# A change to a kernel

A Trainium2 kernel in raw Bass. Each change is traced through the code before it is run; then its result is given, and at the end why.

## The inputs

From the reference program:

~~~python
D_MODEL = 1024
BATCH = 1
SEQ = 1024
DEPTH = 2
N_HEADS = 16
HEAD_DIM = 64
ROPE_THETA = 10000.0
RMS_EPS = 1e-6
NEG_INF = -1e30
BIG = 1e30
NSA_KV_GROUPS = 2
CMP_BLOCK = 32
CMP_STRIDE = 16
CMP_HIDDEN = 256
SEL_BLOCK = 64
SEL_TOP_N = 16
WINDOW = 512
NSA_Q_BLOCK = 32
DSA_KV_RANK = 256
IDX_HEADS = 8
IDX_DIM = 64
DSA_TOP_K_MAX = 256
DSA_Q_BLOCK = 128
D_FF = 2816
CONV_WIDTH = 3
NSA_Q_W = N_HEADS * HEAD_DIM
NSA_KV_W = NSA_KV_GROUPS * HEAD_DIM
NSA_IN_W = NSA_Q_W + 6 * NSA_KV_W + 3 * N_HEADS
DSA_IN_W = N_HEADS * HEAD_DIM + DSA_KV_RANK + IDX_HEADS * IDX_DIM + IDX_DIM + IDX_HEADS
N_NSA = (DEPTH + 1) // 2
N_DSA = DEPTH // 2
kernel_name = "hybrid_nsa_dsa_convffn_trunk"
_drawn_inputs = setup_inputs
def setup_inputs(seed: int = 0) -> dict:
    key = jax.random.key(seed)
    ks = jax.random.split(key, 20)
    dh = HEAD_DIM
    def nrm(k, shape, scale):
        return jax.random.normal(k, shape, dtype=jnp.float32) * scale
    return {
        "x": nrm(ks[0], (BATCH, SEQ, D_MODEL), 1.0),
        "norm_g": 1.0 + nrm(ks[1], (DEPTH, 4, D_MODEL), 0.02),
        "nsa_w_in": nrm(ks[2], (N_NSA, D_MODEL, NSA_IN_W), D_MODEL ** -0.5),
        "nsa_cmp_pe_k": nrm(ks[3], (N_NSA, CMP_BLOCK, dh), 0.1),
        "nsa_cmp_w1_k": nrm(ks[4], (N_NSA, CMP_BLOCK * dh, CMP_HIDDEN), (CMP_BLOCK * dh) ** -0.5),
        "nsa_cmp_w2_k": nrm(ks[5], (N_NSA, CMP_HIDDEN, dh), CMP_HIDDEN ** -0.5),
        "nsa_cmp_pe_v": nrm(ks[6], (N_NSA, CMP_BLOCK, dh), 0.1),
        "nsa_cmp_w1_v": nrm(ks[7], (N_NSA, CMP_BLOCK * dh, CMP_HIDDEN), (CMP_BLOCK * dh) ** -0.5),
        "nsa_cmp_w2_v": nrm(ks[8], (N_NSA, CMP_HIDDEN, dh), CMP_HIDDEN ** -0.5),
        "nsa_w_out": nrm(ks[9], (N_NSA, N_HEADS * dh, D_MODEL), (N_HEADS * dh) ** -0.5),
        "dsa_w_in": nrm(ks[10], (N_DSA, D_MODEL, DSA_IN_W), D_MODEL ** -0.5),
        "dsa_kv_norm": 1.0 + nrm(ks[11], (N_DSA, DSA_KV_RANK), 0.02),
        "dsa_w_uk": nrm(ks[12], (N_DSA, DSA_KV_RANK, dh), DSA_KV_RANK ** -0.5),
        "dsa_w_uv": nrm(ks[13], (N_DSA, DSA_KV_RANK, dh), DSA_KV_RANK ** -0.5),
        "dsa_w_out": nrm(ks[14], (N_DSA, N_HEADS * dh, D_MODEL), (N_HEADS * dh) ** -0.5),
        "ffn_w_up": nrm(ks[15], (DEPTH, D_MODEL, 2 * D_FF), D_MODEL ** -0.5),
        "ffn_conv_w": nrm(ks[16], (DEPTH, CONV_WIDTH, 2 * D_FF), CONV_WIDTH ** -0.5),
        "ffn_conv_b": nrm(ks[17], (DEPTH, 2 * D_FF), 0.02),
        "ffn_w_down": nrm(ks[18], (DEPTH, D_FF, D_MODEL), D_FF ** -0.5),
    }
def setup_inputs(seed=0):
    import zlib
    import numpy as np
    out = dict(_drawn_inputs(seed))
    spreads = {}
    factors = {'nsa_cmp_pe_k': 2.682, 'dsa_kv_norm': 4.97}
    for name, (base, spread) in spreads.items():
        noise = np.random.default_rng([zlib.crc32(name.encode()), seed]).standard_normal(out[name].shape)
        drawn = base * np.exp(spread * noise) if base else spread * noise
        out[name] = __import__('jax').numpy.asarray(drawn.astype(out[name].dtype))
    for name, factor in factors.items():
        out[name] = (out[name] * factor).astype(out[name].dtype)
    return out
~~~

## The kernel

This version passes the check below. Parts that the changes do not touch are left out, as marked.

~~~python
import concourse.bass as bass
from concourse import mybir
from collections import namedtuple
from contextlib import ExitStack
F32 = mybir.dt.float32
F32R = mybir.dt.float32r
BF16 = mybir.dt.bfloat16
I32 = mybir.dt.int32
I16 = mybir.dt.int16
U16 = mybir.dt.uint16
ALU = mybir.AluOpType
ACT = mybir.ActivationFunctionType
# ... lines 13 to 16 left out
DT = D // P
# ... lines 18 to 21 left out
PAIRS = NH // 2
DFF = 2816
CT_FF = DFF // P
HALF_GROUPS = CT_FF // 2
GROUPS = 2 * HALF_GROUPS
# ... lines 27 to 31 left out
class WeightPlan:
# ... lines 33 to 37 left out
    def one(self, raw, split, done):
        n = self.n
        self.loads[raw] += 1
        info = dict(n=n, raw=raw, split=split, landed=16 * self.loads[raw],
                    raw_before=self.last_raw[raw], free=self.last_done[split])
        self.last_raw[raw] = n
        self.last_done[split] = done
        self.n += 1
        return info
    def loop(self, slots, count, free, done):
        period = len(slots)
        infos = []
        for b, (raw, split) in enumerate(slots):
# ... lines 51 to 56 left out
            infos.append(dict(n=(n, period), raw=raw, split=split,
                              landed=(16 * (self.loads[raw] + before), 16 * len(same_raw)),
                              raw_before=(n - dr, period), free=free[b]))
        for b, (raw, split) in enumerate(slots):
            self.loads[raw] += count
            self.last_raw[raw] = self.n + period * (count - 1) + b
            self.last_done[split] = done[b]
        self.n += period * count
        return infos
def at(value, it):
    return value[0] + value[1] * it if isinstance(value, tuple) else value
ROUNDS = 2 * PAIRS
# ... lines 69 to 81 left out
def attention_units(kinds, order):
    units, groups = [], 0
    for r in range(ROUNDS):
        for n, kind in enumerate(kinds):
            rb = r * len(kinds) + n
            if kind == "cmp":
                units.append(Unit(r, kind, 0, 0, 0, QUARTER, False, True, True, groups, rb))
                groups += 2
                continue
# ... lines 91 to 97 left out
def attention_peaks(kinds, order):
    peaks = []
    for r in range(ROUNDS):
# ... lines 101 to 108 left out
class AttentionPlan:
    def __init__(self, kinds, dense, order):
        self.kinds, self.nb, self.order = kinds, len(kinds), order
# ... lines 112 to 117 left out
        self.opens = {r: min(x for x, u in enumerate(self.units) if u.r == r) for r in range(ROUNDS)}
        self.ends = {r: max(x for x, u in enumerate(self.units) if u.r == r) for r in range(ROUNDS)}
        self.closes = {u.rb: x for x, u in enumerate(self.units) if u.last}
# ... lines 121 to 126 left out
    def place_peaks(self):
# ... lines 128 to 155 left out
        self.total = {r: sum(p.r <= r for p in self.peaks) for r in range(ROUNDS)}
        cmp_peaks = "cmp" in self.kinds
        self.extra = {r: (2 * (r + 1) if cmp_peaks else 0) + sum(hf for _, hf in self.order[:r + 1])
                      for r in range(ROUNDS)}
    def place_chains(self):
        self.sums_at, self.apply_at, self.low_at, self.spread_at, self.rows_at, self.loads_at = (
            {} for _ in range(6))
        for rb, x in self.closes.items():
# ... lines 164 to 167 left out
            if (rb + 1) % self.nb == 0:
                self.low_at.setdefault(self.step(t + 13.5), []).append(rb // self.nb)
        for r, s in self.rows_step.items():
            self.rows_at.setdefault(s, []).append(r)
        for r in range(ROUNDS):
# ... lines 173 to 175 left out
def ffn_order():
    order = [("up", 0, t) for t in range(4)]
    for g in range(GROUPS):
        if g + 1 < GROUPS:
            order += [("up", g + 1, t) for t in range(4)]
        order += [("down", g, c) for c in range(2)]
    return order
def trunk(nc, A, out):
    ctx = ExitStack()
    with ctx:
        def semaphore(name):
# ... lines 187 to 237 left out
        def attention_buffers(B, prefix, ns, nb):
# ... lines 239 to 315 left out
        def bank(b):
            return PS[:, b, :]
        x_save = nc.dram_tensor("x_save", [P, DT, T], F32).ap()
        gate_save = nc.dram_tensor("gate_save", [3 * NH, T], F32).ap()
        qh_save = nc.dram_tensor("qh_save", [ROUNDS, P, HALF], F32).ap()
        ql_save = nc.dram_tensor("ql_save", [ROUNDS, P, HALF], F32).ap()
        raw_save = nc.dram_tensor("raw_save", [PAIRS, P, HALF], F32).ap()
        r_save = [nc.dram_tensor(f"r_save{n}", [3 * ROUNDS, 2, HALF], F32).ap() for n in range(2)]
        plan = WeightPlan()
        out_mm = semaphore("out_mm")
# ... lines 326 to 334 left out
        plans = [AttentionPlan(("full", "near", "cmp"), 0.0, [(r // 2, r % 2) for r in range(ROUNDS)]),
                 AttentionPlan(("full",), 0.08, [(r % PAIRS, r // PAIRS) for r in range(ROUNDS)])]
        def attention_weights(n, infos, first):
            infos["q"] = [plan.one((first + m) % 2, (first + m) % 3, (proj, 16 * n + 2 * m + 2))
# ... lines 339 to 341 left out
            infos["out"] = [plan.one((k + 1) % 2, (k + 1) % 3, (out_mm, 16 * n + k + 1))
                            for k in range(2 * DT)]
        L0 = {}
        L0["kv"] = [plan.one(n % 2, n % 3, (k0_mm, 2 * n + 2)) for n in range(7)]
        L0["w1"] = [plan.one((7 + n) % 2, (7 + n) % 3, (c_mm, n + 1)) for n in range(8)]
        attention_weights(0, L0, 15)
        def ffn_plan(n):
            f = dict(up=[[None] * 4 for _ in range(GROUPS)], down=[[None] * 2 for _ in range(GROUPS)])
            for b, (kind, g, c) in enumerate(ffn_order()):
                gg = GROUPS * n + g
                done = (up_mm, 4 * gg + c + 1) if kind == "up" else (down_mm, DT * (gg + 1))
# ... lines 353 to 355 left out
        L1 = {}
        L1["c"] = [plan.one(n % 2, n % 3, (k1_mm, (4, 5, 6, 8)[n])) for n in range(4)]
        L1["i"] = [plan.one((4 + j) % 2, (4 + j) % 3, (i_mm, j + 1)) for j in range(4)]
        attention_weights(1, L1, 8)
# ... lines 360 to 363 left out
        def load(sp, info, src, shape=None, it=0):
            if info["raw_before"] is not None:
                sp.wait_ge(w_split, at(info["raw_before"], it) + 1)
            dst = WR[:, info["raw"], :]
            if shape:
                dst = dst.rearrange("p (k n) -> p k n", k=shape)
            sp.dma_start(dst, src).then_inc(w_raw[info["raw"]], 16)
        def split(pool, info, it=0, after=False):
            r, s = info["raw"], info["split"]
            if after:
                pool.wait_ge(w_split, info["n"])
            pool.wait_ge(w_raw[r], at(info["landed"], it))
            if info["free"] is not None:
                sem, value, step = (*info["free"], 0)[:3]
                pool.wait_ge(sem, value + step * it if step else value)
            nc.gpsimd.tensor_tensor(TOUCH[:, :], WR[:, r, 0:1], WR[:, r, 0:1], ALU.mult)
            nc.gpsimd.tensor_scalar(WH[:, s, :], WR[:, r, :], 1.0, 0.0, ALU.mult,
                                    ALU.add).then_inc(w_hi, 1)
            pool.wait_ge(w_hi, at(info["n"], it) + 1)
            nc.gpsimd.tensor_tensor(WL[:, s, :], WR[:, r, :], WH[:, s, :].bitcast(F32),
                                    ALU.subtract).then_inc(w_split, 1)
        def high_split_act(act, info):
            r, x = info["raw"], info["split"]
            act.wait_ge(w_raw[r], info["landed"])
            act.wait_ge(*info["free"])
            act.wait_ge(w_hi, info["n"])
            nc.scalar.activation(WH[:, x, :], WR[:, r, :], ACT.Copy).then_inc(w_hi, 1)
        def low_split_dve(dve, info):
            r, x = info["raw"], info["split"]
            dve.wait_ge(w_hi, info["n"] + 1)
            dve.wait_ge(w_split, info["n"])
            nc.vector.tensor_tensor(WL[:, x, :], WR[:, r, :], WH[:, x, :].bitcast(F32),
                                    ALU.subtract).then_inc(w_split, 1)
        def weights(info):
            s = info["split"]
# ... lines 399 to 404 left out
        def project(dst, info, hf, k0=0, k1=DT):
            wh, wl = weights(info)
            tok = slice(hf * HALF, (hf + 1) * HALF)
            for k in range(k0, k1):
                last = product(dst, wh[:, k, :], wl[:, k, :], HH[:, k, tok], HL[:, k, tok],
                               k == 0, k == DT - 1)
            return last
# ... lines 412 to 424 left out
        n_sq, n_acc, n_sum, n_root, n_rec, n_y, n_x, n_h, n_hh, n_hl = (
            [semaphore(f"n_{what}{hf}") for hf in range(2)]
# ... lines 427 to 429 left out
        gains = {(0, "pre"): (0, 0)}
        for site in range(1, 5):
            layer_no, first = (site - 1) // 2, 1 if site % 2 else 3
            gains[site, "post"] = (layer_no, first)
            if site < 4:
                gains[site, "pre"] = (site // 2, 2 if site % 2 else 0)
        site_buf = [0, 1, 1, 2, 2]
        def pass_no(site, kind):
            return 0 if site == 0 else 2 * site - (1 if kind == "post" else 0)
        def tokens(hf):
            return slice(hf * HALF, (hf + 1) * HALF)
        def normalized(engine, hf, site):
            engine.wait_ge(n_hl[hf], 8 * (site + 1))
# ... lines 443 to 446 left out
        def post_square_act(act, site, hf, dt, src):
            b = site_buf[site]
            if dt >= 2:
                act.wait_ge(n_acc[hf], summed(site, "post", dt - 2))
            elif hf == 1:
                act.wait_ge(n_acc[0], summed(site, "post", dt + 6))
            nc.scalar.activation(SQ[b][:, dt % 2, :], src, ACT.Square).then_inc(n_sq[hf], 1)
        def pre_square_act(act, site, hf, dt):
            b = site_buf[site]
            act.wait_ge(n_x[hf], 8 * (site - 1) + dt + 1)
            if dt >= 3:
                act.wait_ge(n_acc[hf], summed(site, "pre", dt - 3))
            elif hf == 1:
                act.wait_ge(n_hl[0], 8 * (site + 1))
            else:
                act.wait_ge(n_hl[1], 8 * site)
            nc.scalar.activation(SQ[b][:, 2 + dt % 3, :], XT[b][:, dt, tokens(hf)],
                                 ACT.Square).then_inc(n_sq[hf], 1)
        def root_act(act, site, kind, hf):
            act.wait_ge(n_sum[hf], pass_no(site, kind) + 1)
            nc.scalar.activation(RT[site_buf[site]][:, hf, :], bank(7), ACT.Sqrt, bias=EPSC[:, 0:1],
                                 scale=1.0 / D).then_inc(n_root[hf], 1)
# ... lines 469 to 472 left out
        def sum_dve(dve, site, kind, hf, dt):
            b, k = site_buf[site], pass_no(site, kind)
            slot = (lambda x: x % 2) if kind == "post" else (lambda x: 2 + x % 3)
            dve.wait_ge(n_sq[hf], 8 * k + dt + 1)
            first = SQ[b][:, slot(0), :] if dt == 1 else RT[b][:, hf, :]
            if dt >= 2:
                dve.wait_ge(n_acc[hf], summed(site, kind, dt - 1))
            nc.vector.tensor_tensor(RT[b][:, hf, :], first, SQ[b][:, slot(dt), :],
                                    ALU.add).then_inc(n_acc[hf], 1)
        def reciprocal_dve(dve, site, kind, hf):
            k, r = pass_no(site, kind), RT[site_buf[site]][:, hf, :]
            dve.wait_ge(n_root[hf], k + 1)
            nc.vector.reciprocal(r, r).then_inc(n_rec[hf], 1)
            dve.wait_ge(n_rec[hf], k + 1)
        def post_apply_dve(dve, site, hf, d0, d1):
            b = site_buf[site]
            if d0 == 0 and site in (1, 3):
                dve.wait_ge(restored, 16 * (1 if site == 1 else 2))
            for x in range(d0, d1 + 1):
                if x < d1:
                    y = Y[b - 1][:, x, tokens(hf)]
                    nc.vector.scalar_tensor_tensor(
                        out=y, in0=y, scalar=g_col(*gains[site, "post"], x), in1=RT[b][:, hf, :],
                        op0=ALU.mult, op1=ALU.mult).then_inc(n_y[hf], 1)
                if x > d0:
                    x_old = XT[b][:, x - 1, tokens(hf)]
                    dve.wait_ge(n_y[hf], 8 * (site - 1) + x)
                    nc.vector.tensor_tensor(x_old, x_old, Y[b - 1][:, x - 1, tokens(hf)],
                                            ALU.add).then_inc(n_x[hf], 1)
        def pre_apply_dve(dve, site, hf, dt):
            b = site_buf[site]
            if dt >= 3:
                dve.wait_ge(n_hl[hf], 8 * site + dt - 2)
            nc.vector.scalar_tensor_tensor(
                out=SQ[b][:, 2 + dt % 3, :], in0=XT[b][:, dt, tokens(hf)],
                scalar=g_col(*gains[site, "pre"], dt), in1=RT[b][:, hf, :], op0=ALU.mult,
                op1=ALU.mult).then_inc(n_h[hf], 1)
        def low_dve(dve, site, hf, dt):
            tok = tokens(hf)
            dve.wait_ge(n_hh[hf], 8 * site + dt + 1)
            nc.vector.tensor_tensor(HL[:, dt, tok], SQ[site_buf[site]][:, 2 + dt % 3, :],
                                    HH[:, dt, tok].bitcast(F32), ALU.subtract).then_inc(n_hl[hf], 1)
        def stat_pe(pe, site, kind, hf):
            b, k = site_buf[site], pass_no(site, kind)
            if (site, kind, hf) != (1, "post", 0):
                before = {("post", 0): (1, k - 1), ("pre", 0): (0, k - 1),
                          ("post", 1): (0, k + 1), ("pre", 1): (1, k - 1)}[kind, hf]
# ... lines 520 to 538 left out
        def first_norm_dve(dve):
            for hf in range(2):
                reciprocal_dve(dve, 0, "pre", hf)
# ... lines 542 to 546 left out
                for dt in range(DT):
                    tok = tokens(hf)
                    dve.wait_ge(n_hh[hf], dt + 1)
                    nc.vector.tensor_tensor(HL[:, dt, tok], SQ[0][:, hf, dt, :],
                                            HH[:, dt, tok].bitcast(F32),
                                            ALU.subtract).then_inc(n_hl[hf], 1)
# ... lines 553 to 559 left out
        a_rot, a_t1, a_t2, a_qf, a_qhi, a_qlo, a_ready, a_pk, a_md, a_mc, a_me, a_ex, a_pv, a_ov = (
            semaphore("a_" + x) for x in ("rot", "t1", "t2", "qf", "qhi", "qlo", "ready", "pk", "md",
                                          "mc", "me", "ex", "pv", "ov"))
        a_rc, a_rr, a_tm, a_tt, a_hh, a_hl, a_zero = (
            semaphore("a_" + x) for x in ("rc", "rr", "tm", "tt", "hh", "hl", "zero"))
# ... lines 565 to 567 left out
        class Layer:
            def __init__(self, n, B, ns, infos, keys, group):
                self.n, self.plan, self.nb = n, plans[n], plans[n].nb
                self.order = plans[n].order
                self.first_half = max(r for r in range(ROUNDS) if self.order[r][1] == 0) + 1
                self.B, self.ns, self.infos, self.keys, self.group = B, ns, infos, keys, group
                before = plans[:n]
                nb = sum(x.nb for x in before)
                self.q0 = ROUNDS * n
# ... lines 577 to 582 left out
                self.mc0 = sum(x.extra[ROUNDS - 1] for x in before)
                self.me0 = ROUNDS * n
                self.ov0 = 2 * ROUNDS * nb
                self.rb0 = ROUNDS * nb
                self.rc0 = sum(ROUNDS * x.nb for x in before if x.nb > 1)
                self.tt0 = sum(ROUNDS * (x.nb - 1) for x in before)
                self.hl0 = ROUNDS * n
                self.slot0 = [80 * n * len(range(x, ROUNDS, 3)) for x in range(3)]
                self.chain0 = [80 * sum(len(range(x, ROUNDS * p.nb, s)) for p, s in zip(before, (3, 2)))
# ... lines 592 to 600 left out
        A0 = Layer(0, N, 3, L0, dict(full=("KSA", "KSB", "VS"), near=("KWA", "KWB", "VW")),
                   lambda m: m // 4)
        A1 = Layer(1, M, 2, L1, dict(full=("KDA", "KDB", "V")), lambda m: 0)
# ... lines 604 to 618 left out
        def project_queries_pe(pe, a, k, b):
            if k % 2 == 0:
                pe.wait_ge(w_split, a.infos["q"][k // 2]["n"] + 1)
            project(bank(b), a.infos["q"][k // 2], k % 2).then_inc(proj, 1)
# ... lines 623 to 661 left out
        def rows_sp(sp, a, r):
# ... lines 663 to 665 left out
            n = 4 * a.nb
            for h in range(2):
                sp.dma_start(
                    WL[0:a.nb, a.staged(r), h * HALF:(h + 1) * HALF].bitcast(F32).rearrange("b (i q) -> b i q", i=4),
# ... lines 670 to 691 left out
        def ring_pe(pe, a, step):
            for y in a.plan.ring_at.get(step, ()):
                if a.n == 0 and y < a.plan.first_peaks:
                    continue
# ... lines 696 to 750 left out
        def values_pe(pe, a, u):
# ... lines 752 to 760 left out
            else:
                if n.first and n.g >= 2:
                    pe.wait_ge(a_ov, a.ov0 + n.g - 1)
                V = B[a.keys[n.kind][2]]
# ... lines 765 to 785 left out
        def rows_act(act, a, y, r):
# ... lines 787 to 789 left out
            n = 8 * a.nb
# ... lines 791 to 811 left out
        def output_high_act(act, a, r):
            if a.nb == 1:
                act.wait_ge(a_tm, a.rb0 + r + 1)
            else:
                act.wait_ge(a_tt, a.tt0 + (a.nb - 1) * (r + 1))
# ... lines 817 to 819 left out
        def attention_act(act, a):
# ... lines 821 to 823 left out
            for s in range(-1, plan.steps):
                if s == -1:
                    if a.n == 1:
                        rows_act(act, a, plan.first_peaks, 0)
                    else:
                        act.wait_ge(a_t1, a.q0 + ROUNDS)
                        act.wait_ge(a_t2, a.q0 + ROUNDS)
                    for u in range(2):
                        exp_act(act, a, u)
                    continue
                if s + 2 < plan.NU:
                    exp_act(act, a, s + 2)
                for y in plan.ring_at.get(s, ()):
# ... lines 837 to 844 left out
                for r in plan.low_at.get(s, ()):
# ... lines 846 to 848 left out
        def peak_dve(dve, a, y, x):
            p = a.plan.peaks[x]
            B, r, nb, hf = a.B, p.r, a.nb, a.order[p.r][1]
# ... lines 852 to 854 left out
            col = p.h * 4 * nb + a.plan.kinds.index(p.kind) * 4 + p.ii
# ... lines 856 to 885 left out
        def join_peaks_dve(dve, a, r):
            dve.wait_ge(a_md, a.md0 + a.plan.total[r])
            n = 8 if a.nb == 3 else 4
            first, second = (
                a.B["NM"][:, r % 2, o:o + 8 * a.nb].rearrange("p (h c) -> p h c", h=2)[:, :, 0:n]
                for o in (0, 64))
            nc.vector.tensor_tensor(first, first, second, ALU.max).then_inc(a_mc, 1)
        def sums_dve(dve, a, rb):
            slot, r = rb % a.ns, rb // a.nb
            R4, R5 = a.B["R4"][:, slot, :, :], a.B["R5"][:, slot, :, :]
            dve.wait_ge(a_chain[slot], a.chained(rb, 0))
            if a.nb == 1:
# ... lines 898 to 905 left out
        def apply_dve(dve, a, rb):
            slot, r, b = rb % a.ns, rb // a.nb, rb % a.nb
# ... lines 908 to 925 left out
        def attention_dve(dve, a):
# ... lines 927 to 931 left out
            for s in range(-1, plan.steps):
                for y in plan.ring_at.get(s, ()):
# ... lines 934 to 941 left out
                for rb in plan.sums_at.get(s, ()):
                    if a.n == 0 and rb == 0:
                        queries_saved(dve, a)
                    sums_dve(dve, a, rb)
                for rb in plan.apply_at.get(s, ()):
                    apply_dve(dve, a, rb)
                for r in plan.low_at.get(s, ()):
                    output_low_dve(dve, a, r)
        def rows_zero_pool(pool, a, r):
            pool.wait_ge(proj, a.q0 + (12 + 2 * r if a.n == 0 else 2 * PAIRS))
            nc.gpsimd.memset(WL[0:64, a.staged(r), :].bitcast(F32), 0.0).then_inc(a_zero, 1)
        def attention_pool(pool, a):
            for r in range(2 if a.n == 0 else 0, 3):
                rows_zero_pool(pool, a, r)
            if a.n == 1:
                for m in range(PAIRS):
                    late_queries_pool(pool, m)
        def attention_sp(sp, a, wout, layer_no):
            plan = a.plan
            for k in range(2):
                load(sp, a.infos["out"][k], wout(k), DT)
            queries_saved(sp, a)
            for s in range(-1, plan.steps):
                if a.n == 1 and s in LATE_LOADS:
                    late_load_sp(sp, LATE_LOADS[s])
                if a.n == 1 and s in LATE_SAVES:
                    late_save_sp(sp, LATE_SAVES[s])
                for r in plan.loads_at.get(s, ()):
                    if a.n == 1 or r >= 3:
                        load_queries_sp(sp, a, r)
# ... lines 972 to 977 stand in the diff
                    sp.wait_ge(a_ov, a.ov0 + 2 * (rb + 1))
                    for x in range(2):
                        row = a.B["DR"][64 * x:64 * x + 1, slot, :]
                        if plan.units[s].kind == "cmp":
                            sp.dma_start(a.B["R4"][:, slot, x, :], row).then_inc(a_chain[slot], 16)
                        else:
                            sp.dma_start(a.B["R4"][64 * x:64 * x + 64, slot, :, :],
                                         row).then_inc(a_chain[slot], 16)
                for rb in plan.sums_at.get(s, ()):
                    slot = rb % a.ns
# ... lines 988 to 993 stand in the diff
                    for h in range(2):
# ... lines 995 to 1005 stand in the diff
                if k % DT == 0:
# ... lines 1007 to 1022 stand in the diff
                if k == 0:
# ... lines 1024 to 1066 stand in the diff
                self.zero = semaphore(tag + "_zero")
                self.ue = semaphore(tag + "_ue")
                self.ce = semaphore(tag + "_ce")
                self.cv = semaphore(tag + "_cv")
                self.gl = semaphore(tag + "_gl")
                self.mu = semaphore(tag + "_mu")
                self.hh = semaphore(tag + "_hh")
                self.hl = semaphore(tag + "_hl")
                self.da = semaphore(tag + "_da")
        f = Ffn("f")
        FIRST_HALVES = [(0, 0), (1, 0), (0, 1), (1, 1)]
        HALVES_DONE = [1, 0, 1, 2]
        STAT_POST = {0: 1, 12: 0}
        STAT_PRE = {3: 1, 15: 0}
        HIGHS = {5: (1, 0, 3), 6: (1, 3, 6), 7: (1, 6, 8), 17: (0, 0, 3), 18: (0, 3, 6), 19: (0, 6, 8)}
        APPLIES = {4: (1, 0, 3), 5: (1, 3, 6), 6: (1, 6, 8), 16: (0, 0, 3), 17: (0, 3, 6), 18: (0, 6, 8)}
        def ffn_tile(n, b):
            kind, g, c = ffn_order()[b]
            return F[n][kind][g][c]
        def ffn_place(g):
            return 0 if g == 0 else 4 + 6 * (g - 1)
        TILES = len(ffn_order())
        def step_site(n, step):
            return 2 * n + (1 if step < HALF_GROUPS else 2)
# ... lines 1091 to 1105 stand in the diff
            pe.wait_ge(w_split, infos[1]["n"] + 1)
            w = [weights(x) for x in infos]
            for m in range(DT):
                x = DT * gg + m
                if x >= 3:
                    pe.wait_ge(f.da, x - 2)
                for c in range(2):
                    slot = 2 * (g % 2) + c
                    last = product(bank(4 + x % 3), w[c][0][:, m, :], w[c][1][:, m, :],
                                   B["HIDH"][:, slot, :], B["HIDL"][:, slot, :], c == 0, c == 1)
                last.then_inc(f.dn, 1)
        def ffn_pe(pe, n):
            up_pe(pe, n, 0)
            for g in range(GROUPS):
                if g + 1 < GROUPS:
                    up_pe(pe, n, g + 1)
                if g in STAT_POST:
                    stat_pe(pe, step_site(n, g), "post", STAT_POST[g])
                if g in STAT_PRE and (step_site(n, g), "pre") in gains:
                    stat_pe(pe, step_site(n, g), "pre", STAT_PRE[g])
                if n == 1 and 14 <= g < 22:
                    first_outputs_pe(pe, g - 14)
                down_pe(pe, n, g)
        def tap(n, which, ch, vg):
            x = vg * CT_FF + ch
            return TAPS[n][:, which, x:x + 1]
        def up_act(act, n, g):
            gg, B = GROUPS * n + g, FF[n]
            hf = g // HALF_GROUPS
            for c in range(2):
                ch = 2 * (g % HALF_GROUPS) + c
                for vg in range(2):
# ... lines 1138 to 1141 left out
                    act.wait_ge(f.up, q + 1)
# ... lines 1143 to 1153 left out
                    if ffn_place(g) + t + 3 < TILES:
                        high_split_act(act, ffn_tile(n, ffn_place(g) + t + 3))
# ... lines 1156 to 1161 left out
        def convolve_dve(dve, n, g, t):
            gg, B = GROUPS * n + g, FF[n]
            c, vg = t // 2, t % 2
            ch = 2 * (g % HALF_GROUPS) + c
# ... lines 1166 to 1175 left out
            if ffn_place(g) + t + 3 < TILES:
                low_split_dve(dve, ffn_tile(n, ffn_place(g) + t + 3))
# ... lines 1178 to 1190 left out
        def down_dve(dve, n, g, m0, m1):
            gg, hf = GROUPS * n + g, g // HALF_GROUPS
            for m in range(m0, m1):
# ... lines 1194 to 1196 left out
                if g % HALF_GROUPS == 0:
# ... lines 1198 to 1200 left out
        def ffn_act(act, n):
# ... lines 1202 to 1204 left out
            for g in range(GROUPS):
                if g + 1 < GROUPS:
# ... lines 1207 to 1209 left out
                    for b in range(ffn_place(g + 1) + 7, min(ffn_place(g + 1) + 9, TILES)):
                        high_split_act(act, ffn_tile(n, b))
# ... lines 1212 to 1216 left out
                if g in STAT_POST:
                    root_act(act, site, "post", STAT_POST[g])
                if n == 1 and 14 <= g < 22:
                    first_outputs_act(act, g - 14)
                if (site, "pre") not in gains:
                    continue
# ... lines 1223 to 1225 left out
                if g in STAT_PRE:
                    root_act(act, site, "pre", STAT_PRE[g])
                if g in HIGHS:
                    hf, d0, d1 = HIGHS[g]
                    for dt in range(d0, d1):
# ... lines 1231 to 1234 left out
            root_act(act, 2 * n + 2, "post", 1)
            if n == 0:
                for dt in range(DT):
                    pre_square_act(act, 2, 1, dt)
                root_act(act, 2, "pre", 1)
                for dt in range(DT):
                    high_act(act, 2, 1, dt)
        def ffn_dve(dve, n):
            B = FF[n]
            nc.vector.memset(B["U"][:, :, 0:2], 0.0).then_inc(f.zero, 1)
            def up(g):
# ... lines 1246 to 1250 left out
            up(0)
# ... lines 1252 to 1254 left out
            for g in range(GROUPS):
                if g + 1 < GROUPS:
                    up(g + 1)
# ... lines 1258 to 1262 left out
                    for b in range(ffn_place(g + 1) + 7, min(ffn_place(g + 1) + 9, TILES)):
                        low_split_dve(dve, ffn_tile(n, b))
                    hidden_low_dve(dve, n, g + 1, 1)
                else:
                    for m in range(DT + 2):
                        if m < DT:
                            down_dve(dve, n, g, m, m + 1)
                        if m >= 3:
                            sum_dve(dve, 2 * n + 2, "post", 1, m - 2)
                    break
                site = step_site(n, g)
                if g == 11:
                    for dt in range(1, DT):
                        sum_dve(dve, site, "post", 0, dt)
                if g in (0, 12):
                    reciprocal_dve(dve, site, "post", STAT_POST[g])
                    post_apply_dve(dve, site, STAT_POST[g], 0, 4)
                if g in (1, 13):
                    post_apply_dve(dve, site, STAT_POST[g - 1], 4, DT)
                if (site, "pre") not in gains:
                    continue
                if g in (2, 14):
                    for dt in range(1, DT):
                        sum_dve(dve, site, "pre", 1 if g == 2 else 0, dt)
                if g in STAT_PRE:
                    reciprocal_dve(dve, site, "pre", STAT_PRE[g])
                if g in HIGHS:
                    hf, d0, d1 = HIGHS[g]
                    for dt in range(d0, d1):
                        low_dve(dve, site, hf, dt)
                if g in APPLIES:
                    hf, d0, d1 = APPLIES[g]
                    for dt in range(d0, d1):
                        pre_apply_dve(dve, site, hf, dt)
            reciprocal_dve(dve, 2 * n + 2, "post", 1)
            post_apply_dve(dve, 2 * n + 2, 1, 0, DT)
            if n == 0:
                for dt in range(1, DT):
                    sum_dve(dve, 2, "pre", 1, dt)
                reciprocal_dve(dve, 2, "pre", 1)
                for dt in range(DT + 1):
                    if dt < DT:
                        pre_apply_dve(dve, 2, 1, dt)
                    if dt > 0:
                        low_dve(dve, 2, 1, dt - 1)
        def last_norm_pe(pe, n):
            stat_pe(pe, 2 * n + 2, "post", 1)
            if n == 0:
                stat_pe(pe, 2, "pre", 1)
        def ffn_sp(sp, n):
# ... lines 1313 to 1315 left out
            for kind, g, c in ffn_order():
                tile = 2 * (g % HALF_GROUPS)
                if kind == "up":
                    col = (tile + c // 2) * P + (c % 2) * DFF
                    load(sp, p["up"][g][c], wu[:, :, col:col + P], DT)
                else:
                    load(sp, p["down"][g][c], wd[tile + c])
# ... lines 1323 to 1339 left out
        def prep0_loads(sp):
            for j in range(2):
                load(sp, L0["kv"][j], columns("nsa_w_in", kv_columns(j)), DT)
        def prep0_sp(sp):
            S = sem0
            for j in range(2, 7):
                load(sp, L0["kv"][j], columns("nsa_w_in", kv_columns(j)), DT)
            sp.wait_ge(saved, 16)
            for hf in range(2):
                normalized(sp, hf, 0)
# ... lines 1350 to 1359 left out
            for kv, name in enumerate(("nsa_cmp_w1_k", "nsa_cmp_w1_v")):
                src = A[name][0].rearrange("(s p) n -> p s n", p=P)
                for j in range(4):
                    load(sp, L0["w1"][4 * kv + j], src[:, 4 * j:4 * j + 4, :], 4)
# ... lines 1364 to 1369 left out
            for m in range(2):
                load(sp, L0["q"][m], nsa_q(m), DT)
# ... lines 1372 to 1376 left out
            for m in range(PAIRS):
                if m + 2 < PAIRS:
                    load(sp, L0["q"][m + 2], nsa_q(m + 2), DT)
                for k in (2 * m, 2 * m + 1):
                    save_queries_sp(sp, A0, k, N["QHQ"][:, k % 2, :], N["QLQ"][:, k % 2, :])
                    if k in (10, 12, 14):
                        load_queries_sp(sp, A0, k // 2 - 5)
                    if k == 14:
                        rows_sp(sp, A0, 0)
        def prep0_pool(pool):
            a = A0
            for x in L0["kv"] + L0["w1"] + L0["q"][0:2]:
                split(pool, x)
            for k in range(ROUNDS):
# ... lines 1391 to 1394 left out
                if k % 2 and k // 2 + 2 < PAIRS:
                    split(pool, L0["q"][k // 2 + 2])
                if k in (13, 14):
                    rows_zero_pool(pool, a, k - 13)
        def prep0_pe(pe):
            S, a = sem0, A0
# ... lines 1401 to 1409 left out
            for u in range(14):
                j, hf = FIRST_HALVES[u] if u < 4 else (u // 2, u % 2)
                pe.wait_ge(w_split, L0["kv"][j]["n"] + 1)
                normalized(pe, hf, 0)
                if u >= 4:
                    pe.wait_ge(S["ev"], u - 3)
                last = project(bank((2 * j + hf) % 4), L0["kv"][j], hf)
# ... lines 1417 to 1420 left out
            for q in range(8):
                kv, j = q // 4, q % 4
                info = L0["w1"][q]
# ... lines 1424 to 1427 left out
                for st in range(4):
                    for ht in range(2):
                        c = st * 256 + ht * P
                        last = product(PS[:, 2 * kv + ht, 0:P], WH[:, info["split"], c:c + P],
                                       WL[:, info["split"], c:c + P],
# ... lines 1433 to 1452 left out
            for k in range(ROUNDS):
# ... lines 1454 to 1464 left out
        def prep0_act(act):
            S, a = sem0, A0
            act.wait_ge(saved, 16)
            for hf in range(2):
                normalized(act, hf, 0)
            act.wait_ge(S["zero"], 1)
            keys = 0
            for u in range(15):
# ... lines 1473 to 1510 left out
                if u >= 1 and (u - 1) // 2 in VAL_TILES:
# ... lines 1512 to 1515 left out
                    V = N["VS"] if j == 3 else N["VW"]
# ... lines 1517 to 1549 left out
            for k in range(ROUNDS + 1):
                if k < ROUNDS:
# ... lines 1552 to 1557 left out
                if k == ROUNDS - 1:
# ... lines 1559 to 1572 left out
        def prep0_dve(dve):
            S, a = sem0, A0
            dve.wait_ge(saved, 16)
            for hf in range(2):
                normalized(dve, hf, 0)
# ... lines 1578 to 1665 left out
            for k in range(ROUNDS + 1):
# ... lines 1667 to 1671 left out
                if k < ROUNDS:
# ... lines 1673 to 1686 left out
                if k < ROUNDS:
# ... lines 1688 to 1709 left out
        def late_load_sp(sp, m):
# ... lines 1711 to 1714 left out
            else:
                sp.wait_ge(a_qlo, A1.q0 + PAIRS + m - 1)
# ... lines 1717 to 1721 left out
        def late_queries_pool(pool, m):
            a, e, x = A1, PAIRS + m, m % 2
# ... lines 1724 to 1737 left out
        def late_high_act(act, m):
            a, e, x = A1, PAIRS + m, m % 2
# ... lines 1740 to 1743 left out
        def late_save_sp(sp, m):
            e, k, x = PAIRS + m, 2 * m + 1, m % 2
            sp.wait_ge(a_qlo, A1.q0 + e + 1)
# ... lines 1747 to 1753 left out
        def prep1_loads(sp):
            for j, col in enumerate((1024, 1152)):
                load(sp, L1["c"][j], columns("dsa_w_in", col), DT)
        def prep1_sp(sp):
            S, a = sem1, A1
            for j, col in ((2, 1728), (3, 1736)):
                load(sp, L1["c"][j], columns("dsa_w_in", col), DT)
            sp.wait_ge(saved, 32)
            for hf in range(2):
                normalized(sp, hf, 2)
# ... lines 1764 to 1770 left out
            for j in range(4):
                load(sp, L1["i"][j], columns("dsa_w_in", 1280 + P * j), DT)
            for m in range(2):
                load(sp, L1["q"][m], dsa_q(m), DT)
            for m in range(PAIRS + 1):
                if m < PAIRS:
# ... lines 1777 to 1781 left out
                    if m + 2 < PAIRS:
                        load(sp, L1["q"][m + 2], dsa_q(m + 2), DT)
# ... lines 1784 to 1791 left out
        def prep1_pool(pool):
            S, a = sem1, A1
            split(pool, L1["c"][0], after=True)
            for x in L1["c"][1:] + L1["i"] + L1["q"][0:2]:
                split(pool, x)
            for m in range(PAIRS):
# ... lines 1798 to 1803 left out
                if m + 2 < PAIRS:
                    split(pool, L1["q"][m + 2])
# ... lines 1806 to 1810 left out
        def prep1_pe(pe):
# ... lines 1812 to 1817 left out
            def sums():
# ... lines 1819 to 1824 left out
            def queries(j, k0, k1):
                info = L1["i"][j]
# ... lines 1827 to 1856 left out
            for x, (j, hf) in enumerate(LATENT_UNITS):
                pe.wait_ge(w_split, L1["c"][j]["n"] + 1)
                normalized(pe, hf, 2)
# ... lines 1860 to 1864 left out
                project(bank(x % 4), L1["c"][j], hf).then_inc(k1_mm, 1)
                if x == 5:
                    sums()
# ... lines 1868 to 1898 left out
            for k in range(ROUNDS):
# ... lines 1900 to 1902 left out
                if k >= 4:
                    pe.wait_ge(a_rot, A1.q0 + k - 3)
                project_queries_pe(pe, A1, k, 4 + k % 4)
        def prep1_act(act):
            S, a = sem1, A1
# ... lines 1908 to 1949 left out
            for hf in range(2):
                normalized(act, hf, 2)
# ... lines 1952 to 2097 left out
        def prep1_dve(dve):
# ... lines 2099 to 2136 left out
            for hf in range(2):
                normalized(dve, hf, 2)
# ... lines 2139 to 2285 left out
        def _(sp):
# ... lines 2287 to 2293 left out
            for n, name in enumerate(("nsa_cmp_pe_k", "nsa_cmp_pe_v")):
                sp.dma_start(ROWS[66 + 16 * n:82 + 16 * n, 0, :],
                             A[name][0].rearrange("(s e) d -> s (e d)", e=2)).then_inc(rows, 16)
            taps = A["ffn_conv_w"].rearrange("l t (c p) -> (l t c) p", p=P)
            biases = A["ffn_conv_b"].rearrange("l (c p) -> (l c) p", p=P)
            for src, r0, r1, at0 in ((taps, 0, 128, 0), (taps, 128, 256, 128), (taps, 256, 264, 256),
                                     (biases, 0, 88, 264)):
                tile, row = 1 + at0 // P, at0 % P
                sp.dma_start(ROWS[row:row + r1 - r0, tile, :], src[r0:r1, :]).then_inc(rows, 16)
            prep0["sp_loads"](sp)
            sp.wait_ge(x_ev[0], 8)
            sp.wait_ge(x_ev[1], 8)
            sp.dma_start(x_save, XT[0][:, :, :]).then_inc(saved, 16)
            prep0["sp"](sp)
            attention_sp(sp, A0, lambda m: w_out("nsa_w_out", m), 0)
            ffn_sp(sp, 0)
            prep1["sp_loads"](sp)
            for hf in range(2):
                residual(sp, hf, 2)
            sp.dma_start(x_save, XT[1][:, :, :]).then_inc(saved, 16)
            prep1["sp"](sp)
            attention_sp(sp, A1, lambda m: w_out("dsa_w_out", m), 1)
            ffn_sp(sp, 1)
            for x, (t, hd) in enumerate(ORDER):
                sp.wait_ge(xo_ev[x % 2], x // 2 + 1)
                sp.dma_start(output(2 * t + hd), XO[:, x, :]).then_inc(stored, 16)
            sp.wait_ge(stored, 16 * 8)
            for x in range(3):
                sp.wait_ge(stored_first[x], 16 * (3 if x < 2 else 2))
        @block.gpsimd
# ... lines 2324 to 2335 stand in the diff
                act.wait_ge(x_tr, n + 1)
                nc.scalar.activation(XT[0][:, 4:8, (n // 2) * P:(n // 2 + 1) * P],
                                     bank(n % 4).rearrange("p (d t) -> p d t", d=4),
                                     ACT.Copy).then_inc(x_ev[1], 1)
            act.wait_ge(ready, 1)
            for s in x_ev:
                act.wait_ge(s, 8)
            first_norm_act(act)
            prep0["act"](act)
            attention_act(act, A0)
            outproj_act(act, A0, 0)
            ffn_act(act, 0)
            prep1["act"](act)
            attention_act(act, A1)
            outproj_act(act, A1, 1)
            ffn_act(act, 1)
            for x in range(1, 8, 2):
                act.wait_ge(xo_tr, x + 1)
                nc.scalar.activation(XO[:, x, :], bank(x % 4), ACT.Copy).then_inc(xo_ev[1], 1)
        @block.vector
        def _(dve):
            nc.vector.memset(EPSC[:, :], EPS)
            nc.vector.memset(ONES[:, :], 1.0).then_inc(ready, 1)
            dve.sem_inc(out_ev, 4)
            for n in range(0, 16, 2):
                dve.wait_ge(x_tr, n + 1)
                nc.vector.tensor_copy(XT[0][:, 0:4, (n // 2) * P:(n // 2 + 1) * P],
                                      bank(n % 4).rearrange("p (d t) -> p d t", d=4)).then_inc(x_ev[0], 1)
            for n in range(4):
# ... lines 2365 to 2377 left out
            attention_dve(dve, A0)
            outproj_dve(dve, A0, 0)
            ffn_dve(dve, 0)
            prep1["dve"](dve)
            attention_dve(dve, A1)
            outproj_dve(dve, A1, 1)
# ... lines 2384 to 2388 left out
        def _(pe):
# ... lines 2390 to 2411 left out
            attention_pe(pe, A0)
            outproj_pe(pe, A0, 0)
# ... lines 2414 to 2416 left out
            attention_pe(pe, A1)
            outproj_pe(pe, A1, 1)
# ... lines 2419 to 2468 left out
~~~

## The check

Each version is built for the chip and then run in the instruction-level simulator with its race detector on. The run must end, and the outputs must be finite and agree with the reference within bounds. A version can fail by a data race, a semaphore race, a deadlock, NaN or inf, wrong values, a read of memory that it has not written, or a refusal by the build. The simulator fills memory that was never written with NaN and refuses most reads of bytes that still belong to an earlier tile. The race detector takes semaphore waits and drains, with what follows from them, as order. Queue order serves between TensorE's matmuls and transposes, except in the row-tile case below; on another engine it does not order a compute instruction's write after an earlier compute instruction's read, whatever the distance. It also counts as data races, when nothing orders them, two engines on one PSUM bank and 32-partition quadrant, reads included; two matmuls from different row tiles of one tiling mode into one bank and quadrant; and two Pool instructions in which different Q7 cores both read or both write the same 16 partitions, the cores being counted from each operand's start partition. A wait on an engine's compute instruction covers its earlier compute instructions. Most reads of SBUF or PSUM bytes last written under another tensor's name are refused, padding included.

## Change 1, to the kernel above

~~~diff
--- before.py
+++ after.py
@@ -972,6 +972,8 @@
                 for r in plan.rows_at.get(s, ()):
                     if a.n == 1 or r >= 1:
                         rows_sp(sp, a, r)
+                if s == plan.closes[plan.nb * (ROUNDS - 1)]:
+                    load(sp, a.infos["out"][2], wout(2), DT)
                 if 0 <= s < plan.NU and s == plan.closes[plan.units[s].rb]:
                     rb = plan.units[s].rb
                     slot = rb % a.ns
@@ -988,6 +990,8 @@
                     sp.wait_ge(a_rr, a.rb0 + rb + 1)
                     sp.dma_start(r_save[a.n][rb].rearrange("h (p j) -> p h j", j=4),
                                  a.B["R5"][:, slot, :, :]).then_inc(a_chain[slot], 16)
+                    if rb == plan.nb * ROUNDS - 1:
+                        load(sp, a.infos["out"][3], wout(3), DT)
                 for rb in plan.spread_at.get(s, ()):
                     slot = rb % a.ns
                     sp.wait_ge(a_chain[slot], a.chained(rb, 1))
@@ -995,11 +999,11 @@
                         sp.dma_start(a.B["RB"][64 * h:64 * h + 64, slot, :],
                                      r_save[a.n][rb, h:h + 1, :].broadcast_to([64, HALF])
                                      ).then_inc(a_chain[slot], 16)
-            for k in range(2, 4):
+            for k in range(4, 8):
                 load(sp, a.infos["out"][k], wout(k), DT)
             sp.wait_ge(a_hl, a.hl0 + ROUNDS)
             sp.dma_start(XT[layer_no + 1][:, :, :], x_save).then_inc(restored, 16)
-            for k in range(4, 2 * DT):
+            for k in range(8, 2 * DT):
                 load(sp, a.infos["out"][k], wout(k % DT), DT)
         def outproj_pe(pe, a, n):
             for k in range(2 * DT):
@@ -1007,16 +1011,22 @@
                     pe.wait_ge(a_hl, a.hl0 + (a.first_half if k == 0 else ROUNDS))
                 pe.wait_ge(w_split, a.infos["out"][k]["n"] + 1)
                 pe.wait_ge(out_ev, 16 * n + k + 1)
-                project(bank(k % 4), a.infos["out"][k], k // DT).then_inc(out_mm, 1)
                 if k == DT:
+                    project(bank(k % 4), a.infos["out"][k], 1, 0, DT // 2)
                     stat_pe(pe, 2 * n + 1, "post", 0)
-                if k == DT + 5:
+                    project(bank(k % 4), a.infos["out"][k], 1, DT // 2, DT).then_inc(out_mm, 1)
+                else:
+                    project(bank(k % 4), a.infos["out"][k], k // DT).then_inc(out_mm, 1)
+                if k == DT + 4:
                     stat_pe(pe, 2 * n + 1, "pre", 0)
-        def after_outproj(a, n, k):
-            return a.infos["out"][k + 3] if k + 3 < 2 * DT else ffn_tile(n, k + 3 - 2 * DT)
+        def outproj_pool(pool, a, n):
+            for k in range(2 * DT):
+                split(pool, a.infos["out"][k])
+            for b in range(3):
+                split(pool, ffn_tile(n, b))
         def outproj_act(act, a, n):
             site = 2 * n + 1
-            squares, highs = {2: (0, 3), 3: (3, 6), 4: (6, 8)}, {6: (0, 4), 7: (4, 8)}
+            squares, highs = {1: (0, 3), 2: (3, 8)}, {5: (0, 3), 6: (3, 8)}
             for k in range(2 * DT):
                 hf, m = k // DT, k % DT
                 act.wait_ge(out_mm, 16 * n + k + 1)
@@ -1024,43 +1034,41 @@
                     act.wait_ge(a_hl, a.hl0 + ROUNDS)
                 post_square_act(act, site, hf, m, bank(k % 4))
                 nc.scalar.activation(Y[n][:, m, tokens(hf)], bank(k % 4), ACT.Copy).then_inc(out_ev, 1)
-                high_split_act(act, after_outproj(a, n, k))
+                if k == DT - 1:
+                    root_act(act, site, "post", 0)
                 if hf == 0:
                     continue
-                if m == 0:
-                    root_act(act, site, "post", 0)
                 for dt in range(*squares.get(m, (0, 0))):
                     pre_square_act(act, site, 0, dt)
-                if m == 5:
+                if m == 4:
                     root_act(act, site, "pre", 0)
                 for dt in range(*highs.get(m, (0, 0))):
                     high_act(act, site, 0, dt)
         def outproj_dve(dve, a, n):
             site = 2 * n + 1
-            applies, sums = {1: (0, 4), 2: (4, 8)}, {3: (1, 3), 4: (3, 8)}
-            products = {6: (0, 4), 7: (4, 8)}
-            for k in range(2 * DT):
-                hf, m = k // DT, k % DT
-                low_split_dve(dve, after_outproj(a, n, k))
-                if m:
-                    sum_dve(dve, site, "post", hf, m)
-                if hf == 0:
-                    continue
-                if m == 0:
-                    reciprocal_dve(dve, site, "post", 0)
-                if m in applies:
-                    post_apply_dve(dve, site, 0, *applies[m])
-                for dt in range(*sums.get(m, (0, 0))):
-                    sum_dve(dve, site, "pre", 0, dt)
-                if m == 5:
-                    reciprocal_dve(dve, site, "pre", 0)
-                if m in products:
-                    d0, d1 = products[m]
-                    for dt in range(d0, d1 + 1):
-                        if dt < d1:
-                            pre_apply_dve(dve, site, 0, dt)
-                        if dt > d0:
-                            low_dve(dve, site, 0, dt - 1)
+            def products(d0, d1):
+                for dt in range(d0, d1 + 1):
+                    if dt < d1:
+                        pre_apply_dve(dve, site, 0, dt)
+                    if dt > d0:
+                        low_dve(dve, site, 0, dt - 1)
+            for m in range(1, DT):
+                sum_dve(dve, site, "post", 0, m)
+            reciprocal_dve(dve, site, "post", 0)
+            post_apply_dve(dve, site, 0, 0, 4)
+            sum_dve(dve, site, "post", 1, 1)
+            post_apply_dve(dve, site, 0, 4, 8)
+            sum_dve(dve, site, "post", 1, 2)
+            for dt in range(1, DT):
+                sum_dve(dve, site, "pre", 0, dt)
+            for m in (3, 4):
+                sum_dve(dve, site, "post", 1, m)
+            reciprocal_dve(dve, site, "pre", 0)
+            products(0, 3)
+            sum_dve(dve, site, "post", 1, 5)
+            products(3, 8)
+            for m in (6, 7):
+                sum_dve(dve, site, "post", 1, m)
         class Ffn:
             def __init__(self, tag):
                 self.up, self.dn = up_mm, down_mm
@@ -1091,15 +1099,19 @@
         def up_pe(pe, n, g):
             gg, infos = GROUPS * n + g, F[n]["up"][g]
             hf = g // HALF_GROUPS
-            if g % HALF_GROUPS == 0:
-                normalized(pe, hf, 2 * n + 1)
             for t in range(4):
                 pe.wait_ge(w_split, infos[t]["n"] + 1)
                 if g == 0:
                     pe.wait_ge(out_ev, 16 * (n + 1) + t + 1)
                 else:
                     pe.wait_ge(f.ue, 4 * (gg - 1) + t + 1)
-                project(bank(t), infos[t], hf).then_inc(f.up, 1)
+                if g % HALF_GROUPS == 0 and t == 0:
+                    for k in range(DT):
+                        pe.wait_ge(n_hl[hf], 8 * (2 * n + 1) + k + 1)
+                        last = project(bank(t), infos[t], hf, k, k + 1)
+                    last.then_inc(f.up, 1)
+                else:
+                    project(bank(t), infos[t], hf).then_inc(f.up, 1)
         def down_pe(pe, n, g):
             gg, B, infos = GROUPS * n + g, FF[n], F[n]["down"][g]
             pe.wait_ge(f.hl, 2 * gg + 2)
@@ -2324,12 +2336,10 @@
         def _(pool):
             prep0["pool"](pool)
             attention_pool(pool, A0)
-            for x in L0["out"][0:3]:
-                split(pool, x)
+            outproj_pool(pool, A0, 0)
             prep1["pool"](pool)
             attention_pool(pool, A1)
-            for x in L1["out"][0:3]:
-                split(pool, x)
+            outproj_pool(pool, A1, 1)
         @block.scalar
         def _(act):
             for n in range(1, 16, 2):
~~~

### Trace

1. Hunks in diff order.
   - `attention_sp`: the load of out[2] moves to the step `closes[nb*15]` and out[3] to the last `sums_at`. Touches WR, `w_split`, `w_raw`.
   - After the loop: loads 4..7, the restore of XT, then 8..15.
   - `outproj_pe`: k=8 is cut in two around the post stat. The pre stat moves from k=13 to k=12.
   - `outproj_pool` is new: it splits out[0..15] and ffn tiles 0..2. Touches WH, WL, TOUCH, `w_hi`, `w_split`.
   - `outproj_act`: no high splits. The post root is at k=7, squares at m=1,2, the pre root at m=4, highs at m=5,6.
   - `outproj_dve`: no low splits, and a new straight order of sums, applies and products.
   - `up_pe`: `normalized` is replaced by per-k waits at t==0.
   - Pool block: calls `outproj_pool`.

2. Raw slots. Out[k] uses raw (k+1)%2, so out[2] reuses raw 1 after out[0], and out[3] reuses raw 0 after out[1]. `load` waits `w_split >= raw_before+1`. That increment sits on the WL write, the last reader of WR, so the overwrite is ordered. Per raw slot the issue order is still 0,2,4,... and 1,3,5,..., matching `landed`. Only one DMA per `w_raw` is in flight, because the split required the previous one to have landed.

3. Can the early loads jam SP? Out[2] needs Pool's split of out[0]. Pool gets there after `attention_pool`, and raw 1 was loaded before the loop. The split also waits `free`. Staging rows live in WL: for layer 0 `rows_zero_pool` waits proj 12, 14, 16 for r=0,1,2. Those are the ends of q tiles 5,6,7 in split slots 20%3=2, 21%3=0 and 22%3=1. If rounds rotate over three slots, slot 1 ends with round 14, slot 2 with round 15 and slot 0 with round 13.
   - Out[0] (slot 1) therefore needs round 14. SP asks at the close of block 45, the first block of round 15.
   - Out[1] (slot 2) needs round 15. SP asks at the sums of the last block.
   - In layer 1 `closes[15]` is the last block, and SP waits for that block's `a_ov` next anyway.
   The definition of `staged` and lines 339 to 341, where a release for staging could be entered, are left out. The placement fits per-round releases. No printed line shows a cycle.

4. Would out[2]'s split now overwrite staging in slot 0? Its slot's last round under that rotation is 13, earlier than round 14, which out[0] already awaits on the same in-order Pool stream. This closes in layer 0 as far as the printed lines go. Layer 1's rotation is left out.

5. Pool splits. `free` for out[3] is `(out_mm, 16n+1)`, the matmul that read slot 1. That PE work waited `w_split` of out[0], so Pool's own earlier read of WH in slot 1 is ordered too. WL reads WH after `w_hi >= n+1`. The operands are SBUF only, legal on GpSimd. All Pool operands start at the same partition, so each core keeps its own 16.
   - Handover to ffn b=3: `high_split_act` waits `w_hi >= n` and `low_split_dve` waits `w_split >= n`. Counts continue with tile 3, since `ffn_place(0)+0+3 = 3`. Old k=13..15 covered tiles 0..2, as now, so no tile is skipped or doubled.
   - `prep1_pool` keeps `after=True`.

6. Restore. SP loads 4..7 first. Out[7] waits the split of out[5], which waits `out_mm` 16n+3. PE k=0..3 use the four initial `out_ev` credits. DVE needs `restored` only in `post_apply_dve`, after sum 7, hence after k=7. That needs out[7], issued before the restore. No cycle.

7. PE k=8. `project(...,1,0,4)` starts at k==0 and does not stop; the second call stops at 7. Bank 0 stays an open group while the stat writes bank 7. The Trainium skill's PSUM page says the first matmul's clearing covers only its own bank, so the partial sum survives. The stat waits DVE sums through m=7, which need Act's square of k=7 (`out_mm` 8). Act's root at k=7 then waits `n_sum`. Nothing in that circle needs `out_mm` 9. PE's `out_ev` 16n+9 needs five copies, already made.

8. Act and DVE by hand in the second half:
   - Act k=8: square waits sum 6. k=9: square waits sum 7, then pre squares 0..2 wait `n_x` 1..3 from apply(0,4).
   - DVE: sum(1,1) needs k=9's square, issued before those pre squares.
   - Act k=10: square waits sum(1,1), then pre squares 3..7 wait `n_x` up to 8 and pre sums up to 4.
   - DVE: apply(4,8), then sum(1,2), needing k=10's square, issued first. Pre sums 1..7 interleave three slots: sum 1 needs squares 0,1, and square 7 needs sum 4.
   - Act k=11, 12 wait sums 1 and 2, both done. DVE sums 3,4 need squares of k=11,12. Act m=4 root waits PE's stat at k=12, which waits pre sums. DVE's reciprocal follows.
   - Act k=13 waits sum 3, done, then highs 0..2 against products(0,3). DVE sum 5 needs k=13's square, before the highs.
   - Act k=14 waits sum 4, then highs 3..7 against products(3,8). k=15 waits sum 5. Sums 6,7 finish. No deadlock.

9. Memory order there. DVE reads Y after `n_root`; the root at k=7 follows all hf=0 copies on Act, so the wait covers them. Pre sum 1 overwrites RT after the last apply, whose `n_y` wait covers the RT reads. `pre_apply_dve` dt=3 waits low 0. Post slots 0/1 pass from hf 0 to hf 1 through sums 6 and 7. HH of hf 0 is rewritten at k=13, after `out_mm` 8.

10. `up_pe`. The waits are 8*site+1..8*site+8, and the last equals the removed value. `low_dve` waited `n_hh`, so HH is covered as well. Start at k==0 and stop at k==7 hold across the eight calls. For t=1..3 all halves are known.

11. Removed DVE and Act split waits. DVE's last sum waits the square of k=15, which followed `out_mm` 16, before the `U` memset.

12. Forecast: nothing printed breaks. The riskiest new access is Pool's WH/WL write for out[2] while attention still runs. It is held by `pool.wait_ge(sem, ...)` on `free` and by the in-order split of out[0]. The unseen release values leave some chance of a hang or race at the early loads.

Verdict before the run: it passes the check (chance of passing: 81 in 100).

### Result

The version passed the check.

## Why change 1 passed

A near version failed with a data race:

~~~text
RaceCondition: Single-core race (core 0)
READ(RT_b) without proper synchronization with prior op WRITE(RT_b) which is DVE instruction #1161, but this READ is only synchronized with DVE instructions through #1160.
Prior Instruction I-10458 : DVE TensorTensor wait:S[n_acc0]>=8 out=[dt.float32@RT_b_set:[[1024, 128], [1, 512]]] in=[dt.float32@RT_b_set:[[1024, 128], [1, 512]], dt.float32@SQ_b_set+2048:[[2560, 128], [1, 512]]] op=AluOpType.add  update:S[n_acc0]++1
[cut]
~~~

From that version to this one:

~~~diff
--- before.py
+++ after.py
@@ -1058,9 +1058,7 @@
             post_apply_dve(dve, site, 0, 0, 4)
             sum_dve(dve, site, "post", 1, 1)
-            sum_dve(dve, site, "pre", 0, 1)
-            sum_dve(dve, site, "pre", 0, 2)
             post_apply_dve(dve, site, 0, 4, 8)
             sum_dve(dve, site, "post", 1, 2)
-            for dt in range(3, DT):
+            for dt in range(1, DT):
                 sum_dve(dve, site, "pre", 0, dt)
             for m in (3, 4):
~~~

The place most easily broken is the new straight order in `outproj_dve`. `RT[b][:, hf, :]` first holds the reciprocal root that `post_apply_dve` reads as `in1`. `sum_dve(..., "pre", 0, 1)` then reuses it as the accumulator.

Here both applies come before the loop `for dt in range(1, DT)`. The last tensor_tensor of `post_apply_dve(dve, site, 0, 4, 8)` also follows `dve.wait_ge(n_y[hf], 8 * (site - 1) + x)` with x = 8, so all eight reads of RT are finished before pre sum 1 writes it.

The near version put pre sums 1 and 2 between the two applies. The message's writer is an add into RT_b with a wait of 8 on `n_acc0`. Its SQ operand at +2048 is slot 4, which is `2 + x % 3` for dt = 2. Eight is seven post sums plus one pre sum, so the writer is pre sum 2. The reader is likely the first product of `post_apply_dve(..., 4, 8)`, which has no `n_acc` wait. A wait alone would still leave squares where reciprocals belong (not run).

The deciding rule, that queue order on DVE does not order a read after a write, comes from the message. The Trainium skill's VectorE page agrees: the DRAIN does not make such a read safe.

On a chip. No chip run of this version is shown, and a pass in the simulator leaves that open.

The trace in hindsight. The forecast was right. Step 9 decided it: "Pre sum 1 overwrites RT after the last apply, whose `n_y` wait covers the RT reads" is exactly what the near version breaks, although the step gives it one line and step 12 names the Pool split of out[2] as the riskiest access instead. Steps 3 and 4 rested on a guessed rotation of `staged` and on the left-out lines 339 to 341. Step 8's waits lean on `summed`, whose body is also left out. The pass settles the doubt about a hang or race at the early loads, for the simulator.

To carry over. When a reordering on one DVE queue moves sums and applies that share a buffer, list what the buffer holds at each read, and find the semaphore wait between each write and the neighbouring reads in both directions.
